# A change to a kernel

A Trainium2 kernel in Tile. Each change is traced through the code before it is run; then its result is given, and at the end why.

## The inputs

From the reference program:

~~~python
D_MODEL = 1024
BATCH = 1
SEQ = 1024
DEPTH = 1
EPS = 1e-6
CHUNK = 128
GM_GROUPS = 8
GM_GROUP_DIM = 64
GM_WIDTH = GM_GROUPS * GM_GROUP_DIM
WINDOW = 128
Q_HEADS = 8
KV_HEADS = 2
Q_PER_KV = Q_HEADS // KV_HEADS
HEAD_DIM = 64
ATTN_WIDTH = Q_HEADS * HEAD_DIM
KV_WIDTH = KV_HEADS * HEAD_DIM
REL_BUCKETS = 32
REL_MAX_EXACT = REL_BUCKETS // 2
REL_MAX_DIST = 128
N_GROUPS_MOE = 4
EXPERTS_PER_GROUP = 4
N_EXPERTS = N_GROUPS_MOE * EXPERTS_PER_GROUP
TOP_K = 2
EXPERT_FF = 512
MASK_VALUE = -1e30
SPLIT_SIZES = (GM_WIDTH, GM_WIDTH, ATTN_WIDTH, KV_WIDTH, KV_WIDTH, D_MODEL, D_MODEL)
SPLIT_POINTS = tuple(int(v) for v in np.cumsum(SPLIT_SIZES)[:-1])
IN_WIDTH = int(sum(SPLIT_SIZES))
kernel_name = "hybrid_gmlp_swa_sink_hiermoe_block"
_drawn_inputs = setup_inputs
def setup_inputs(seed: int = 0) -> dict:
    key = jax.random.key(seed)
    ks = jax.random.split(key, 20)
    f32 = jnp.float32
    nrm = lambda k, shape, scale: jax.random.normal(k, shape, f32) * scale
    L = DEPTH
    return {
        "x": jax.random.normal(ks[0], (BATCH, SEQ, D_MODEL), f32),
        "attn_norm_g": 1.0 + nrm(ks[1], (L, D_MODEL), 0.02),
        "w_in": nrm(ks[2], (L, D_MODEL, IN_WIDTH), D_MODEL ** -0.5),
        "gm_v_norm_g": 1.0 + nrm(ks[3], (L, GM_WIDTH), 0.02),
        "gm_w_spatial": nrm(ks[4], (L, GM_GROUPS, CHUNK, CHUNK), CHUNK ** -0.5),
        "gm_b_spatial": 1.0 + nrm(ks[5], (L, GM_GROUPS, CHUNK), 0.02),
        "attn_sinks": nrm(ks[6], (L, Q_HEADS), 0.5),
        "rel_bias": nrm(ks[7], (REL_BUCKETS, Q_HEADS), 0.5),
        "w_proj_a": nrm(ks[8], (L, GM_WIDTH, D_MODEL), GM_WIDTH ** -0.5),
        "w_proj_b": nrm(ks[9], (L, ATTN_WIDTH, D_MODEL), ATTN_WIDTH ** -0.5),
        "w_out": nrm(ks[10], (L, D_MODEL, D_MODEL), D_MODEL ** -0.5),
        "ffn_norm_g": 1.0 + nrm(ks[11], (L, D_MODEL), 0.02),
        "router_group_w": nrm(ks[12], (L, D_MODEL, N_GROUPS_MOE), D_MODEL ** -0.5),
        "router_group_b": nrm(ks[13], (L, N_GROUPS_MOE), 0.01),
        "router_expert_w": nrm(ks[14], (L, N_GROUPS_MOE, D_MODEL, EXPERTS_PER_GROUP), D_MODEL ** -0.5),
        "router_expert_b": nrm(ks[15], (L, N_GROUPS_MOE, EXPERTS_PER_GROUP), 0.01),
        "expert_w_gate": nrm(ks[16], (L, N_EXPERTS, D_MODEL, EXPERT_FF), D_MODEL ** -0.5),
        "expert_w_up": nrm(ks[17], (L, N_EXPERTS, D_MODEL, EXPERT_FF), D_MODEL ** -0.5),
        "expert_w_down": nrm(ks[18], (L, N_EXPERTS, EXPERT_FF, D_MODEL), EXPERT_FF ** -0.5),
        "final_norm_g": 1.0 + nrm(ks[19], (D_MODEL,), 0.02),
    }
def setup_inputs(seed=0):
    import zlib
    import numpy as np
    out = dict(_drawn_inputs(seed))
    spreads = {}
    factors = {'attn_norm_g': 2.819,
     'gm_v_norm_g': 25.859,
     'gm_b_spatial': 14.624,
     'attn_sinks': 49.842,
     'router_group_b': 42.664,
     'router_expert_b': 64.0,
     'final_norm_g': 8.038,
     'ffn_norm_g': 8.0}
    for name, (base, spread) in spreads.items():
        noise = np.random.default_rng([zlib.crc32(name.encode()), seed]).standard_normal(out[name].shape)
        drawn = base * np.exp(spread * noise) if base else spread * noise
        out[name] = __import__('jax').numpy.asarray(drawn.astype(out[name].dtype))
    for name, factor in factors.items():
        out[name] = (out[name] * factor).astype(out[name].dtype)
    return out
~~~

## The kernel

This version passes the check below. Parts that the changes do not touch are left out, as marked.

~~~python
import math
from contextlib import ExitStack
import concourse.bass as bass
import concourse.tile as tile
from concourse import mybir
from concourse._compat import with_exitstack
from concourse.masks import make_identity
F32 = mybir.dt.float32
F32R = mybir.dt.float32r
BF16 = mybir.dt.bfloat16
I32 = mybir.dt.int32
AF = mybir.ActivationFunctionType
# ... lines 13 to 16 left out
P = 128
# ... lines 18 to 22 left out
HT = 4
HS = HT * P
NH = 8
HD = 64
# ... lines 27 to 80 left out
):
# ... lines 82 to 91 left out
    dram = ctx.enter_context(tc.tile_pool(name="dram", bufs=1, space=DRAM))
# ... lines 93 to 95 left out
    const = ctx.enter_context(tc.tile_pool(name="const", bufs=1))
    small = ctx.enter_context(tc.tile_pool(name="small", bufs=2))
    rawp = ctx.enter_context(tc.tile_pool(name="rawp", bufs=3))
    ringp = ctx.enter_context(tc.tile_pool(name="ringp", bufs=5))
    t4 = ctx.enter_context(tc.tile_pool(name="t4", bufs=6))
    slots = ctx.enter_context(tc.tile_pool(name="slots", bufs=12))
    ps = ctx.enter_context(tc.tile_pool(name="ps", bufs=1, space=PSUM))
    def tmp4(shape, dt, name):
        t = t4.tile([P, XW], F32, tag="t4", name=name)
        n = math.prod(shape[1:])
        v = t[0 : shape[0], 0:n]
        if dt != F32:
            v = v.bitcast(dt)
        if len(shape) > 2:
            names = " ".join("abc"[: len(shape) - 1])
            v = v.rearrange(
# ... lines 112 to 119 stand in the diff
        return ps.tile([P, 512], F32, tag="mm", bufs=4, name=name)
    def ps_tp(name):
        return ps.tile([P, 512], F32, tag="tp", bufs=2, name=name)
    def ps_sc(name):
        return ps.tile([P, 512], F32, tag="sc", bufs=2, name=name)
    ident = const.tile([P, P], F32, name="ident")
    make_identity(nc, ident)
    def split_hi_lo(hi, lo, src, scale=None):
        if scale is None:
            nc.scalar.activation(hi, src, AF.Copy)
            nc.vector.tensor_tensor(lo, src, hi, ALU.subtract)
        else:
            nc.scalar.activation(hi, src, AF.Copy, scale=scale)
            nc.vector.scalar_tensor_tensor(lo, src, scale, hi, ALU.mult, ALU.subtract)
    def granule(name, srcs, lo=nc.vector):
        raw = rawp.tile([P, 1024], F32, tag="raw", name=f"raw_{name}")
# ... lines 136 to 138 left out
        nc.scalar.activation(w[:, 0, :], raw, AF.Copy)
        lo.tensor_tensor(w[:, 1, :], raw, w[:, 0, :], ALU.subtract)
        return w
    def mm3(acc, lhi, llo, rhi, rlo, start, stop):
        nc.tensor.matmul(acc, lhi, rhi, start=start, stop=False)
        nc.tensor.matmul(acc, lhi, rlo, start=False, stop=False)
        nc.tensor.matmul(acc, llo, rhi, start=False, stop=stop)
    def rsqrt_steps(dst, src, n, name):
        y = small.tile([P, n], I32, tag=f"rs_y{n}", name=f"{name}_y")
        yield nc.vector.tensor_scalar(y, src.bitcast(I32), -0.5, RSQRT_SEED, ALU.mult, ALU.add)
        z = y[:].bitcast(F32)
        for i, c2 in enumerate(RSQRT_C2):
            t = small.tile([P, n], F32, tag=f"rs_t{n}", name=f"{name}_t{i}")
# ... lines 152 to 157 left out
            if i < 2:
                nxt = small.tile([P, n], F32, tag=f"rs_n{n}", name=f"{name}_n{i}")[:]
            yield nc.vector.scalar_tensor_tensor(nxt, t, -3.0 * c2, z, ALU.add, ALU.mult)
            z = nxt
    def rsqrt(*args):
        for _ in rsqrt_steps(*args):
            pass
    def rms_rstd(src, junk, name):
        ssq = small.tile([P, 1], F32, tag="ssq", name=f"{name}_ssq")
        nc.scalar.activation(junk, src, AF.Square, accum_out=ssq)
        ms = small.tile([P, 1], F32, tag="ms", name=f"{name}_ms")
        nc.vector.tensor_scalar(ms, ssq, 1.0 / D, EPS, ALU.mult, ALU.add)
        rstd = small.tile([P, 1], F32, tag="rstd", name=f"{name}_rstd")
        rsqrt(rstd[:], ms[:], 1, name)
        return rstd
    first_rows_of = [0, CAP]
    def first_row(p):
        if p == len(first_rows_of):
            first_rows_of.append(
# ... lines 177 to 182 left out
    class Granules:
# ... lines 184 to 192 left out
        def load(self, g):
# ... lines 194 to 196 left out
            if g >= 12 and g % 9 in (3, 4):
                raw = moe.tile([P, 1024], F32, tag="raw", name=f"raw_e{g}")[:]
            elif g < 6 or 9 <= g < 12 or g >= 12 and g % 9 in (0, 1, 2):
                raw = rawp.tile([P, 1024], F32, tag="raw", name=f"raw_e{g}")[:]
            else:
                raw = tmp4([P, 1024], F32, f"raw_e{g}")
            for view, src in self.srcs(g):
                nc.sync.dma_start(view(raw), src)
            self.raw.append(raw)
        def take(self, g):
# ... lines 207 to 209 left out
            else:
                w = slot8([P, 2, 1024], F32R, f"w_e{g}")
            self.split_tiles.append(w)
        def fill(self, g, pool_lo=(), later=None):
            w, k = self.split_tiles[g], g % 12
            raw, hi, low = self.raw[g], w[:, 0, :], w[:, 1, :]
            if k < KT:
                f = g2T[:, k : k + 1]
                nc.scalar.activation(hi, raw, AF.Copy, scale=f)
                def lo():
                    nc.vector.scalar_tensor_tensor(low, raw, f, hi, ALU.mult, ALU.subtract)
            else:
                nc.scalar.activation(hi, raw, AF.Copy)
                eng = nc.gpsimd if k in pool_lo else nc.vector
                def lo():
                    eng.tensor_tensor(low, raw, hi, ALU.subtract)
            if later is None:
                lo()
            else:
                later.append(lo)
        def split(self, g, *args, **kw):
# ... lines 231 to 233 left out
            self.fill(g, *args, **kw)
# ... lines 235 to 257 left out
    def setup_consts():
# ... lines 259 to 271 left out
        slot = tmp4([P, P], I32, "slot")
        nc.gpsimd.iota(slot, pattern=[[1, P]], base=0, channel_multiplier=0)
# ... lines 274 to 280 left out
    desc4 = misc[:, 0:4]
    ebase = misc[:, 16:32]
    rank_at = misc[:, 32:48]
    ones_b = const.tile([P, P], BF16, name="ones_b")
    up_b = const.tile([P, P], BF16, name="up_b")
    g2T = const.tile([P, KT], F32, name="g2T")
    ids = const.tile([P, NT], I32, name="ids")
    islot = const.tile([P, P], BF16, name="islot")
    iotas = const.tile([P, 2], F32, name="iotas")
    iota_p, iota_h = iotas[:, 0:1], iotas[:, 1:2]
    ecum = const.tile([P, NE], BF16, name="ecum")
    cnt_i = const.tile([P, NE], I32, name="cnt_i")
    dup_i = const.tile([P, NE], I32, name="dup_i")
    dup2_i = const.tile([P, NE], I32, name="dup2_i")
    start_i = const.tile([P, NE], I32, name="start_i")
    base_i = const.tile([P, NE], I32, name="base_i")
# ... lines 297 to 304 stand in the diff
            nc.scalar.dma_start(rb, rel_bias)
            bk = tmp4([32, 384], F32, "bk")
            nc.scalar.dma_start(bk, c_bucket)
            mrow = tmp4([NH, 384], F32, "mrow")
            nc.scalar.dma_start(mrow, c_maskrow.partition_broadcast(NH))
            pb = ps_sc("ps_bias")
            nc.tensor.matmul(pb[0:NH, 0:384], rb, bk, start=True, stop=True)
            nc.vector.tensor_tensor(mrow, pb[0:NH, 0:384], mrow, ALU.add)
            nc.scalar.dma_start(bias_d, mrow)
            rs = []
            for hh in range(2):
                r = tmp4([P, 4, 2 * P], F32, f"r{hh}")
                nc.scalar.dma_start(
                    r, dram_ap(bias_d[:], hh * 4 * 384, [[1, P], [384, 4], [1, 2 * P]])
                )
                rs.append(r)
            return rs
        def reverse_bias(rs):
            nc.gpsimd.tensor_scalar(nsinks, sinks, -1.0, None, ALU.mult)
            anti = tmp4([P, P], F32, "anti")
# ... lines 325 to 329 left out
            for hh, r in enumerate(rs):
                for j in range(2):
# ... lines 332 to 336 left out
                    nc.scalar.activation(
                        bias[:, 4 * hh + 2 * j : 4 * hh + 2 * j + 2, :].rearrange("p a b -> p (a b)"),
                        pr, AF.Copy,
                    )
        def setup_ws(hf):
            wsT = slot8([P, 2, NG, P], F32R, f"wsT_{hf}")
            for hh in range(2):
                w = tmp4([P, 4, P], F32, f"ws{hh}_{hf}")
# ... lines 345 to 351 left out
                pt = ps_tp(f"ps_ws{hh}_{hf}")
                for g in range(4):
                    nc.tensor.transpose(pt[:, g * P : (g + 1) * P], w[:, g, :], ident)
                sl = slice(4 * hh, 4 * hh + 4)
                split_hi_lo(
                    wsT[:, 0, sl, :].rearrange("p g t -> p (g t)"),
                    wsT[:, 1, sl, :].rearrange("p g t -> p (g t)"), pt,
                )
            return wsT
        def load_gB(src, name):
            g = tmp4([P, D], F32, name)
            nc.scalar.dma_start(g, src.partition_broadcast(P))
            return g
        def proj_T(acc, w, xh):
            for k in range(KT):
                mm3(
                    acc, w[:, 0, k, :], w[:, 1, k, :], xh[0][k // 4][:, k % 4, :], xh[1][k // 4][:, k % 4, :],
# ... lines 369 to 386 left out
        def proj_rows(acc, lhi, llo, gs):
            for k in range(KT):
                g = gs[k // 2]
                mm3(acc, lhi(k), llo(k), g[:, 0, k % 2, :], g[:, 1, k % 2, :], k == 0, k == KT - 1)
        def normed_input(hf, got):
            n0 = hf * HT
            xts = {}
            def load(i):
                xts[i] = tmp4([P, D], F32, f"x_{n0 + i}")
# ... lines 396 to 398 left out
            xh = [
                [slot8([P, 4, HS], F32R, f"xh{i}{q}_{hf}") for q in range(2)] for i in range(2)
            ]
            got["xh"] = xh
            for i in range(HT):
                n = n0 + i
                xn = tmp4([P, D], F32, f"xn_{n}")
                rstd = rms_rstd(xts[i], xn, f"n1_{n}")
                nc.vector.scalar_tensor_tensor(xn, xts[i], rstd, gB1, ALU.mult, ALU.mult)
                if i + 1 < HT:
                    load(i + 1)
                yield
                for q in range(2):
                    pt = ps_tp(f"ps_x_{n}_{q}")
                    for k in range(4):
                        nc.tensor.transpose(
                            pt[:, k * P : (k + 1) * P], xn[:, (4 * q + k) * P : (4 * q + k + 1) * P], ident
                        )
                    sl = (slice(None), slice(None), slice(i * P, (i + 1) * P))
                    split_hi_lo(
                        xh[0][q][sl], xh[1][q][sl], pt[:].rearrange("p (k t) -> p k t", t=P)
                    )
                yield
            gmg = got["gmg"] = tmp4([P, GM], F32, f"gmg_{hf}")
            nc.scalar.dma_start(gmg, gm_v_norm_g[0].partition_broadcast(P))
        def first_input():
            got, gs = {}, []
            with tc.manual_schedule(
                engines={mybir.EngineType.SP, mybir.EngineType.Activation, mybir.EngineType.DVE}
            ):
                steps = normed_input(0, got)
                for lo in ((), (nc.vector,), (nc.gpsimd, nc.vector, nc.gpsimd)):
                    for eng in lo:
                        gs.append(row_granule("gv_0_", w_in, C_V, len(gs), eng))
                    next(steps)
                for _ in steps:
                    pass
            return got["xh"], got["gmg"], gs
        def second_input():
            got = {}
            for _ in normed_input(1, got):
                pass
# ... lines 441 to 446 stand in the diff
            for i in range(HT):
                acc = ps_mm(f"ps_gv_{hf}_{i}")
                proj_rows(
                    acc, lambda k: xh[0][k // 4][:, k % 4, tiles[i]],
                    lambda k: xh[1][k // 4][:, k % 4, tiles[i]], gs,
                )
                gv = tmp2(f"gv_{hf}_{i}")
                act = nc.scalar.activation(gv, acc, AF.Gelu_apprx_tanh)
                if hf == 0 and i == 0:
                    with tc.issue_after(act.ins):
                        load_consts()
                st = small.tile([P, 6], F32, tag="bst", name=f"bst_{hf}_{i}")
                nc.vector.bn_stats(st, gv)
                mv = small.tile([P, 2], F32, tag="mv", name=f"mv_{hf}_{i}")
                nc.vector.bn_aggr(mv, st)
                ve = small.tile([P, 1], F32, tag="ve", name=f"ve_{hf}_{i}")
                nc.vector.tensor_scalar(ve, mv[:, 1:2], EPS, None, ALU.add)
                rs = small.tile([P, 1], F32, tag="lnrs", name=f"lnrs_{hf}_{i}")
                rsqrt(rs[:], ve[:], 1, f"ln_{hf}_{i}")
# ... lines 466 to 479 stand in the diff
            vT = tmp2(f"vT_{hf}")
            nc.scalar.activation(vT, acc, AF.Copy)
# ... lines 482 to 491 stand in the diff
                     w_in[:, C_Q + (4 * g + c) * HD : C_Q + (4 * g + c + 1) * HD].rearrange(
                         "(k p) d -> p k d", p=P))
                    for g in range(2)
                ]
# ... lines 496 to 502 stand in the diff
            wsT = setup_ws(hf)
            sv = slot8([P, HT, GM], F32, f"sv_{hf}")
            for g2 in range(NG // 2):
                pp = ps_mm(f"ps_sv_{hf}_{g2}")
                for j in range(2):
                    g = 2 * g2 + j
                    dsl = slice(g * HD, (g + 1) * HD)
                    mm3(
                        pp[:, j * 256 : (j + 1) * 256], wsT[:, 0, g, :], wsT[:, 1, g, :],
                        vln[0][:, :, dsl], vln[1][:, :, dsl], True, True,
                    )
                for j in range(2):
                    g = 2 * g2 + j
                    nc.scalar.activation(
                        sv[:, :, g * HD : (g + 1) * HD],
                        pp[:, j * 256 : (j + 1) * 256].rearrange("p (c d) -> p c d", d=HD),
# ... lines 519 to 521 left out
            aT = [slot8([P, 4, HS], F32R, f"aT{i}_{hf}") for i in range(2)]
            for i in range(HT):
                acc = ps_mm(f"ps_gu_{hf}_{i}")
                proj_rows(
                    acc, lambda k: xh[0][k // 4][:, k % 4, tiles[i]],
                    lambda k: xh[1][k // 4][:, k % 4, tiles[i]], gs,
                )
                gu = tmp2(f"gu_{hf}_{i}")
                nc.scalar.activation(gu, acc, AF.Gelu_apprx_tanh)
                nc.vector.tensor_tensor(sv[:, i, :], sv[:, i, :], gu, ALU.mult)
                pt = ps_tp(f"ps_a_{hf}_{i}")
                for k in range(4):
                    nc.tensor.transpose(pt[:, k * P : (k + 1) * P], sv[:, i, k * P : (k + 1) * P], ident)
                sl = (slice(None), slice(None), tiles[i])
                split_hi_lo(aT[0][sl], aT[1][sl], pt[:].rearrange("p (k t) -> p k t", t=P))
            mg = [slot8([P, 4, HS], F32, f"mg{i}_{hf}") for i in range(2)]
            bT = [slot8([P, 4, HS], F32R, f"bT{i}_{hf}") for i in range(2)]
            def attn_probs(i, g):
                n = t0 + i
                full = n > 0
# ... lines 542 to 559 stand in the diff
                        nc.vector.tensor_tensor_reduce(
                            out=sc[:, c, 0:kw], in0=pp[:, c2 * 256 : c2 * 256 + kw],
                            in1=bias[:, h, b0 : b0 + kw], scale=-1.0, scalar=nsinks[:, h : h + 1],
                            op0=ALU.add, op1=ALU.min, accum_out=nm[:, c : c + 1],
                        )
                        nc.scalar.activation(
                            sc[:, c, 0:kw], sc[:, c, 0:kw], AF.Exp, bias=nm[:, c : c + 1], scale=-1.0,
                            accum_out=den[:, c : c + 1],
                        )
                es = small.tile([P, 4], F32, tag="es", name=f"es_{n}_{g}")
                nc.vector.tensor_tensor(es, nm, sinks[:, 4 * g : 4 * g + 4], ALU.add)
                nc.scalar.activation(es, es, AF.Exp)
                nc.vector.tensor_tensor(den, den, es, ALU.add)
                rden = small.tile([P, 4], F32, tag="rden", name=f"rden_{n}_{g}")
                nc.vector.reciprocal(rden, den)
                for c in range(4):
                    nc.vector.tensor_scalar(
                        sc[:, c, 0:kw], sc[:, c, 0:kw], rden[:, c : c + 1], None, ALU.mult
                    )
# ... lines 579 to 585 stand in the diff
                    pt = ps_tp(f"ps_pt_{n}_{g}_{kb}")
                    for c in range(4):
                        nc.tensor.transpose(
                            pt[:, c * P : (c + 1) * P], sc[:, c, kb * P : (kb + 1) * P], ident
                        )
# ... lines 591 to 604 stand in the diff
                proj_T(acc, w, xh)
                th = tmp2(f"th{br}{j}_{hf}")
                return th, nc.scalar.activation(th, acc, AF.Tanh, scale=0.5)
            def proj(br, j, wp, srcT):
                acc = ps_mm(f"ps_p{br}{j}_{hf}")
                pc = slice((j % 2) * P, (j % 2 + 1) * P)
                for k in range(4):
                    mm3(
                        acc, wp[:, 0, k, pc], wp[:, 1, k, pc], srcT[0][:, k, :], srcT[1][:, k, :],
                        k == 0, k == 3,
                    )
                return acc
            def wp_granule(br, j):
                cs = slice(j * P, (j + 2) * P)
                if br == "a":
                    srcs = [(lambda r: r[:].rearrange("p (k c) -> p k c", c=2 * P),
                             w_proj_a[:, cs].rearrange("(k p) c -> p k c", p=P))]
                else:
                    srcs = [
                        (lambda r, g=g: r[g * HD : (g + 1) * HD, :].rearrange("p (k c) -> p k c", c=2 * P),
                         w_proj_b[g * 256 : (g + 1) * 256, cs].rearrange("(k p) c -> p k c", p=HD))
# ... lines 626 to 628 left out
            chains = [(i, g) for i in range(HT) for g in range(2)]
            live = []
            for j in range(KT):
                live.append((*chains[j], attn_probs(*chains[j])))
# ... lines 633 to 638 left out
                acc = proj("a", j, wp, aT)
                nc.vector.scalar_tensor_tensor(mg[j // 4][:, j % 4, :], th, 1.0, acc, ALU.add, ALU.mult)
# ... lines 641 to 644 left out
            for j in range(KT):
                if j + 1 < KT:
                    ths.append(gate("b", j + 1, C_GB)[0])
                if j == 0:
                    attn_values(*live.pop(0))
                th = ths[j]
                if j % 2 == 0:
                    wp = wp_granule("b", j)
                if j % 4 == 0:
                    ms.append([slot8([P, 4, HS], F32R, f"ms{j}{i}_{hf}") for i in range(2)])
                acc = proj("b", j, wp, bT)
                dst = mg[j // 4][:, j % 4, :]
                nc.vector.scalar_tensor_tensor(th, th, 1.0, acc, ALU.add, ALU.mult)
                nc.vector.tensor_tensor(dst, dst, th, ALU.add)
                split_hi_lo(ms[-1][0][:, j % 4, :], ms[-1][1][:, j % 4, :], dst, scale=0.5)
            hs = [slot8([P, 2, D], F32, f"h{i}_{hf}") for i in range(2)]
            for i in range(HT):
# ... lines 662 to 668 stand in the diff
                    acc = ps_mm(f"ps_o_{hf}_{nh}_{i}")
                    proj_rows(
                        acc, lambda k: ms[k // 4][0][:, k % 4, tiles[i]],
                        lambda k: ms[k // 4][1][:, k % 4, tiles[i]], gs,
                    )
                    h = hs[i // 2][:, i % 2, nh * 512 : (nh + 1) * 512]
                    nc.vector.tensor_tensor(h, acc, h, ALU.add)
                    last = hf == 1 and nh == 1
                    if last and i < 2:
                        granules.split(2 * i)
                        granules.split(2 * i + 1)
                    if last and i == HT - 1:
                        for g in range(4, 12):
                            granules.load(g)
                        region.enter_context(
                            tc.manual_schedule(
# ... lines 685 to 688 left out
                    routed = {i: i for i in range(HT)} if hf == 1 else {1: 0, 3: 2}
                    if nh == 0 or i not in routed:
                        nc.vector.tensor_copy(lg[:, nh, i, :], pl)
                    else:
                        first = routed[i]
                        steps = route(
                            t0 + first, [hs[t // 2][:, t % 2, :] for t in range(first, i + 1)],
                            ssq[:, :, first : i + 1], lg[:, :, first : i + 1, :], pl,
                        )
                        if last and i == HT - 2:
# ... lines 699 to 701 left out
                        else:
                            both = [waiting, steps] if last and i == HT - 1 else [steps]
# ... lines 704 to 708 left out
        def logits(n, nh, h, ssq):
            junk = tmp2(f"junk_{n}_{nh}")
            nc.scalar.activation(junk, h, AF.Square, accum_out=ssq)
            pt = ps_tp(f"ps_h_{n}_{nh}")
            for k in range(4):
                nc.tensor.transpose(pt[:, k * P : (k + 1) * P], h[:, k * P : (k + 1) * P], ident)
            hT = tmp2(f"hT_{n}_{nh}")
            nc.scalar.activation(hT, pt, AF.Copy)
# ... lines 717 to 723 left out
        def small_tile(shape, tag, n):
            return small.tile([P, *shape], F32, tag=tag, name=f"{tag}_{n}")
# ... lines 726 to 733 left out
        def first_max(mx, oh, vals, name):
            full = list(oh.shape)
            tag = "g" if name[0] == "g" else "e"
            wide = (slice(None),) * (len(full) - 1) + (None,)
            t = small.tile(full, F32, tag=f"ft_{tag}", name=f"ft_{name}")
            r = small.tile(full[:-1], F32, tag=f"fr_{tag}", name=f"fr_{name}")
            d = desc4[(slice(None),) + (None,) * (len(full) - 2) + (slice(None),)].to_broadcast(full)
# ... lines 741 to 745 left out
        def place(i, hl, oh):
            if i == 0:
                xlate.extend(ps_mm(f"ps_late_{nh}") for nh in range(2))
            for nh in range(2):
                cs = slice(nh * 512, (nh + 1) * 512)
# ... lines 751 to 754 left out
        def route(n, hs, ssq, lg, pl):
            T = len(hs)
# ... lines 757 to 761 left out
            rstd = small_tile([T], "rstd2", n)
            yield from rsqrt_steps(rstd[:], ms[:], T, f"n2_{n}")
# ... lines 764 to 767 left out
            for i, h in enumerate(hs):
                row, r = tmp4([P, XW], F32, f"row_{n + i}"), rstd[:, i : i + 1]
                rows.append(row)
                if n + i in LATE:
                    hl = slot8([P, 2, D], F32R, f"hl_{n + i}")
                    nc.scalar.activation(hl[:, 0, :], h, AF.Copy, scale=r)
                nc.scalar.activation(row[:, 0:D], h, AF.Copy, scale=r)
                if n + i in LATE:
                    oh = small.tile([P, P], F32R, tag="place", name=f"place_{n}")
                    late.append((hl, oh))
                    for nh in range(2):
                        cs = slice(nh * 512, (nh + 1) * 512)
                        nc.gpsimd.tensor_tensor(hl[:, 1, cs], row[:, cs], hl[:, 0, cs], ALU.subtract)
# ... lines 781 to 785 left out
            for i in range(T):
                r = rstd[:, i : i + 1]
                if i < T - 1:
                    nc.vector.tensor_tensor(l[:, i, :], lg[:, 0, i, :], lg[:, 1, i, :], ALU.add)
                    a, b = l[:, i, :], rbias
                else:
                    nc.vector.scalar_tensor_tensor(
                        l[:, i, :], lg[:, 0, i, :], r, rbias, ALU.mult, ALU.add
                    )
                    a, b = pl, l[:, i, :]
                for dst, c in ((elv[:, i, :], slice(4, 20)), (gl[:, i, :], slice(0, 4))):
# ... lines 797 to 803 left out
            eb = small.tile([P, T, NE], BF16, tag="eb", name=f"eb_{n}")
# ... lines 805 to 807 left out
            if n == NT - 1:
                counts.append(ps_sc("ps_cnt")[:, 0:NE])
# ... lines 810 to 837 left out
            def weights():
                yield nc.vector.tensor_tensor(
                    ge, gl, gm[:, :, None].to_broadcast([P, T, 4]), ALU.subtract
# ... lines 841 to 844 left out
                yield nc.vector.tensor_tensor(dv, v2, v1, ALU.subtract)
# ... lines 846 to 856 left out
            si = small.tile([P, 2, T], I32, tag="si", name=f"si_{n}")
# ... lines 858 to 887 left out
            if n == LATE[0]:
                xearly.append(slot8([P, 2, D], F32, "xearly")[:, 0, :])
                nc.gpsimd.dma_start(xearly[0], xs_d[0:P, 0:D])
            for i in range(T):
                for j in range(2):
# ... lines 893 to 901 left out
                    puts.append(put)
        def clear_queues(j):
            if j == 0:
                zero = tmp4([P, XW], F32, "zero")
                nc.gpsimd.memset(zero, 0.0)
                nc.gpsimd.memset(zero[:, D + 4 : D + 5].bitcast(I32), NOWHERE)
                zeros.append(zero)
            for e in (2 * j, 2 * j + 1):
                nc.scalar.dma_start(xs_d[e * CAP : e * CAP + P, :], zeros[0])
        zeros = []
        puts = []
        late = []
        counts = []
        xearly = []
        xlate = []
        one = small.tile([P, 1], F32, tag="one", bufs=1, name="one")
        nc.gpsimd.memset(one, 1.0)
        nc.scalar.activation(one, one, AF.Square)
        half(1, *half(0, *first_input()))
        pc = counts[0]
        cnt = small_tile([NE], "sp", "cnt")
        nc.vector.tensor_copy(cnt, pc)
        nc.vector.tensor_copy(cnt_i[:, 0:2], pc[:, 0:2])
        for nh in range(2):
# ... lines 926 to 934 stand in the diff
        def inner(v):
            return v[:, None, :].to_broadcast([P, NE, NE])
        def outer(v):
            return v[:, :, None].to_broadcast([P, NE, NE])
        key = row_tile([NE], "rk", "key")
        nc.vector.scalar_tensor_tensor(key, cnt, float(NE * CAP), ebase, ALU.mult, ALU.subtract)
        for e in range(2):
            nc.vector.memset(key[:, e : e + 1], float((4 - e) * S * NE * CAP))
        big = square_tile("big")
        nc.vector.tensor_tensor(big, inner(key), outer(key), ALU.is_gt)
        rank = row_tile([NE], "el", "rank")
        nc.vector.tensor_reduce(rank, big, AX.X, ALU.add)
        at = square_tile("at")
        nc.vector.tensor_tensor(at, inner(rank), outer(rank_at), ALU.is_equal)
        base = row_tile([NE], "cw", "base")
        nc.vector.tensor_tensor(big, at, inner(ebase), ALU.mult)
# ... lines 951 to 959 left out
        place_tables(slice(2, NE), base)
        yield
    def place_tables(ps, base):
        n = ps.stop - ps.start
        cn = cnt[:, ps]
        st = small.tile([P, n], F32, tag="el2", name=f"st_{n}")
        nc.vector.tensor_scalar(st, cn, float(-P), 0.0, ALU.add, ALU.max)
        nc.vector.tensor_tensor(start_i[:, ps], st, base[:, ps], ALU.add)
        dup = small.tile([P, n], F32, tag="oh1", name=f"dup_{n}")
        nc.vector.tensor_scalar(dup, cn, float(P - 1), None, ALU.add)
        up = small.tile([P, n], I32, tag="oh2", name=f"up_{n}")
        nc.vector.tensor_copy(up, dup)
        nc.vector.tensor_scalar(up, up, 7, 7, ALU.logical_shift_right, ALU.logical_shift_left)
        nc.vector.tensor_tensor(dup, up, cn, ALU.subtract)
        for rows, to in ((iota_p, dup_i), (iota_h, dup2_i)):
            far = small.tile([P, n], F32, tag="oh2", name=f"far_{n}")
            nc.vector.tensor_scalar(far, dup, rows, float(NOWHERE), ALU.is_gt, ALU.mult)
            nc.vector.tensor_copy(to[:, ps], far)
    def load_x(src, name, tag="t4", **kw):
        if tag == "t4":
            xt = tmp4([P, XW], F32, f"xt_{name}")
        elif tag == "s8":
            xt = slot8([P, 2 * D], F32, f"xt_{name}")[:, 0:XW]
        else:
            xt = moe.tile([P, XW], F32, tag=tag, bufs=1, name=f"xt_{name}")
        nc.sync.dma_start(xt, src, **kw)
        return xt
    def transpose_x(xt, name, first=4, meta_src=None, xT=None):
        if xT is None:
            xT = slot8([P, 2, KT, P], F32R, f"xT_{name}")
        meta = moe.tile([P, 8], F32, tag="meta", bufs=4, name=f"meta_{name}")
# ... lines 991 to 995 left out
        for q in range(2):
            pt = ps_tp(f"ps_xT_{name}_{q}")
            for k in range(4):
                nc.tensor.transpose(
                    pt[:, k * P : (k + 1) * P], xt[:, (4 * q + k) * P : (4 * q + k + 1) * P], ident
                )
            pts.append(pt[:].rearrange("p (k t) -> p k t", t=P))
        pieces = [(0, first), (first, 4), (4, 8)] if first < 4 else [(0, 4), (4, 8)]
        for k0, k1 in pieces:
            split_hi_lo(
                xT[:, 0, k0:k1, :], xT[:, 1, k0:k1, :], pts[k0 // 4][:, k0 % 4 : k0 % 4 + k1 - k0, :]
            )
        return xT, meta
    def gate_up_of(xT, e, accs):
# ... lines 1010 to 1013 left out
        def gate_up(f, k):
            fs = slice(f * 256, (f + 1) * 256)
            mm3(
# ... lines 1017 to 1021 left out
        xT, meta, e, dup, name, at=None, keep=False, bank=ps_mm, bank_T=ps_sc, accs=None, done=0
    ):
        at = at or (lambda step: None)
        dn = granules.split_tiles[12 * e + KT : 12 * e + 12]
        hT = moe.tile([P, 2, FK, P], F32R, tag="hT", bufs=1, name=f"hT_{name}")
        accs = accs or [bank(f"ps_gu_{name}_{f}") for f in range(2)]
        gate_up = gate_up_of(xT, e, accs)
        def hidden(f):
            hid = moe.tile([P, 256], F32, tag="hid", name=f"hid_{name}_{f}")
# ... lines 1031 to 1033 left out
        def hidden_T(f, hid):
            pt = bank_T(f"ps_hT_{name}_{f}")
            for k in range(2):
                nc.tensor.transpose(pt[:, k * P : (k + 1) * P], hid[:, k * P : (k + 1) * P], ident)
            ks = slice(2 * f, 2 * f + 2)
            split_hi_lo(
                hT[:, 0, ks, :], hT[:, 1, ks, :], pt[:, 0 : 2 * P].rearrange("p (k t) -> p k t", t=P)
# ... lines 1041 to 1058 left out
        cw, parts = moe.tile([P, 1], F32, tag="cw", name=f"cw_{name}"), small.tile([P, 4], F32, tag="es")
        nc.vector.tensor_tensor_reduce(
            out=parts, in0=meta[:, 0:4], in1=own[:, e, :], scale=1.0, scalar=0.0,
# ... lines 1062 to 1086 left out
        yt = moe.tile([P, XW], F32, tag="yt", bufs=1, name=f"yt_{name}")[:, 0:D]
        nc.scalar.activation(yt[:, 0:512], ys[0], AF.Copy, scale=cw)
        nc.vector.tensor_scalar(yt[:, 512:D], ys[1], cw, None, ALU.mult)
        if dup is not None:
            idx_t = moe.tile([P, 1], I32, tag="idx", name=f"idx_{name}")
# ... lines 1092 to 1099 left out
    def last_rows(e):
# ... lines 1101 to 1105 left out
        meta = moe.tile([P, 8], F32, tag="meta2", bufs=1, name=f"meta2_{e}")
        for part in (slice(0, H), slice(H, P)):
            nc.sync.dma_start(meta[part], xs_d[bass.ds(start + H, H), D:XW], cond=n > P)
        return n, load_x(xs_d[bass.ds(start, P), :], f"{e}l", cond=n > P), meta
    def half_tile(xt, xT, meta, e, name, fill):
# ... lines 1111 to 1113 left out
        hi, lo = slice(0, H), slice(H, P)
        pt = ps_tp(f"ps_xT_{name}")
        for k in range(KT):
            nc.tensor.transpose(pt[:, k * H : (k + 1) * H], xt[lo, k * P : (k + 1) * P], ident[lo, lo])
        xT = xT[:, 0]
        ptk = pt[:].rearrange("p (k t) -> p k t", t=H)
        for ks in (slice(0, 2), slice(2, KT)):
            split_hi_lo(xT[:, ks, hi], xT[:, ks, lo], ptk[:, ks, :])
        fill(0)
        cw = moe.tile([P, 1], F32, tag="cw", name=f"cw_{name}")
        parts = small.tile([P, 4], F32, tag="es", name=f"own_{name}")
        nc.vector.tensor_tensor_reduce(
            out=parts, in0=meta[:, 0:4], in1=own[:, e, :], scale=1.0, scalar=0.0,
            op0=ALU.mult, op1=ALU.add, accum_out=cw,
        )
        idx = moe.tile([P, 1], I32, tag="idx", name=f"idx_{name}")
        nc.gpsimd.tensor_tensor(idx, meta[:, 4:5].bitcast(I32), dup2_i[:, e : e + 1], ALU.add)
        hT = moe.tile([P, 2, FK, P], F32R, tag="hT", bufs=1, name=f"hT_{name}")[:, 0]
# ... lines 1132 to 1138 left out
        def hidden(f):
            low = tmp2(f"low_{name}_{f}")[hi]
            nc.scalar.activation(low, accs[f][lo], AF.Copy)
            hid = moe.tile([P, 256], F32, tag="hid", name=f"hid_{name}_{f}")[hi]
# ... lines 1143 to 1147 left out
        def hidden_T(f, hid):
            pt = ps_tp(f"ps_hT_{name}_{f}")[:, 0:P]
            for k in range(2):
                nc.tensor.transpose(
                    pt[:, k * H : (k + 1) * H], hid[:, k * P : (k + 1) * P], ident[hi, hi]
                )
            ks = slice(2 * f, 2 * f + 2)
            split_hi_lo(hT[:, ks, hi], hT[:, ks, lo], pt.rearrange("p (k t) -> p k t", t=H))
# ... lines 1156 to 1176 left out
        yt = moe.tile([P, XW], F32, tag="yt", bufs=1, name=f"yt_{name}")[hi, 0:D]
        for nh in range(2):
            cs = slice(nh * 512, (nh + 1) * 512)
            low = tmp2(f"ylow_{name}_{nh}")[hi]
            nc.scalar.activation(low, ys[nh][lo], AF.Copy, scale=cw[lo])
# ... lines 1182 to 1186 left out
    def more_tiles(e, n, xlast, mlast, fill, first):
        banks = {"bank": ps_sc, "bank_T": ps_tp}
        xT = slot8([P, 2, KT, P], F32R, f"xT_{e}l")
# ... lines 1190 to 1234 left out
    place_tables(slice(0, 2), ebase)
# ... lines 1236 to 1273 left out
    fj = slot8([P, 2, D], F32, "fj")
    fgB, junk = fj[:, 0, :], fj[:, 1, :]
    nc.sync.dma_start(fgB, final_norm_g.partition_broadcast(P))
    def token_rows(meta, dup, name, tag="raw"):
        idx = meta[:, 4:5].bitcast(I32)
        if dup is not None:
            idx_t = moe.tile([P, 1], I32, tag="idx", name=f"idx_{name}")
            nc.gpsimd.tensor_tensor(idx_t, idx, dup, ALU.add)
            idx = idx_t[:]
        if tag == "s8":
            hr = slot8([P, 2, D], F32, f"hr_{name}")[:, 0, :]
        else:
            hr = moe.tile([P, D], F32, tag=tag, name=f"hr_{name}")[:]
        nc.gpsimd.memset(hr, 0.0)
        nc.gpsimd.indirect_dma_start(
            out=hr, out_offset=None, in_=h_d[:],
            in_offset=bass.IndirectOffsetOnAxis(ap=idx, axis=0),
            bounds_check=S - 1, oob_is_err=False,
        )
# ... lines 1293 to 1299 stand in the diff
        nc.vector.scalar_tensor_tensor(row, row, rstd, g, ALU.mult, ALU.mult)
    def add_rows(ys, cw, rows, name):
        ssq = small.tile([P, 2], F32, tag="nm", name=f"ssqf_{name}")
        for nh in range(2):
            cs = slice(nh * 512, (nh + 1) * 512)
            nc.vector.scalar_tensor_tensor(rows[:, cs], ys[nh], cw, rows[:, cs], ALU.mult, ALU.add)
            nc.scalar.activation(junk[:, cs], rows[:, cs], AF.Square, accum_out=ssq[:, nh : nh + 1])
        return ssq
    puts = []
    def put(rows, idx):
        p = nc.gpsimd.indirect_dma_start(
            out=out, out_offset=bass.IndirectOffsetOnAxis(ap=idx, axis=0),
            in_=rows, in_offset=None, bounds_check=S - 1, oob_is_err=False,
        )
        for before in puts:
            tc.declare_no_dep(p.ins, before.ins, reason="an expert has a token once")
        puts.append(p)
    def finish(rows, ssq, idx, name, also=()):
        lo, hi = slice(0, 512), slice(512, D)
        nc.gpsimd.tensor_tensor(rows[:, hi], rows[:, hi], fgB[:, hi], ALU.mult)
        for other in also:
            put(*other)
        nc.vector.tensor_tensor(ssq[:, 0:1], ssq[:, 0:1], ssq[:, 1:2], ALU.add)
        rstd = final_rstd(ssq[:, 0:1], 1, name)
        final_scale(rows[:, lo], rstd, fgB[:, lo])
        nc.scalar.activation(rows[:, hi], rows[:, hi], AF.Copy, scale=rstd)
# ... lines 1326 to 1328 left out
    for m in range(NT):
        if m < 3:
            h = rawp.tile([P, 1024], F32, tag="raw", name=f"hb_{m}")[:]
        else:
            h = tmp4([P, D], F32, f"hb_{m}")
        nc.sync.dma_start(h, h_d[m * P : (m + 1) * P, :])
        hb.append(h)
    ssqs = [small.tile([P, 5 - g], F32, tag="ssq4", name=f"ssqf_{g}") for g in range(2)]
    def squares(m):
        nc.scalar.activation(junk, hb[m], AF.Square, accum_out=ssqs[m // 4][:, m % 4 : m % 4 + 1])
    def all_rows(ys, cw, rows, name):
        rstd = []
        def scale(m):
            r = rstd[m // 4][:, m % 4 : m % 4 + 1]
            if m in (1, 3, 7):
                nc.scalar.activation(hb[m], hb[m], AF.Copy, scale=r)
# ... lines 1345 to 1352 left out
        rstd.append(final_rstd(ssqs[0], 5, f"{name}0"))
        yield
        for m in range(4):
            scale(m)
# ... lines 1357 to 1363 left out
        rstd.append(final_rstd(ssqs[1], 4, f"{name}1"))
        yield
        scale(4)
        scale(5)
        yield
        scale(6)
        scale(7)
        final_scale(rows, rstd[0][:, 4:5], fgB)
# ... lines 1372 to 1379 left out
    other = ps_sc, ps_tp
    ys, cw = expert_tile(xT, meta, e, None, f"{e}", early_squares, keep=True)
    with tc.If(n > P):
# ... lines 1383 to 1389 left out
        ys_l, cw_l = expert_tile(xl, ml, e, None, f"{e}l", beside, True, *other)
# ... lines 1391 to 1393 left out
        with tc.If(n > 2 * P):
            with tc.For_i(1, (n - 1) // P, 1) as j:
# ... lines 1396 to 1401 left out
                ys_m, cw_m = expert_tile(xm, mm, e, None, f"{e}m", None, True, *other)
                finish(rows_m, add_rows(ys_m, cw_m, rows_m, f"{e}m"), idx_m, f"{e}m")
    with tc.If(n <= P):
        for _ in all_rows(ys, cw, rows, f"{e}b"):
# ... lines 1406 to 1430 left out
def kernel(**inputs):
# ... lines 1432 to 1439 left out
    for name in _INS + _CONSTS:
        a = _np.ascontiguousarray(inputs[name] if name in inputs else consts[name])
        arrays[f"in_{name}_dram"] = a
        args.append(nc.dram_tensor(f"in_{name}_dram", a.shape, _mybir.dt.from_np(a.dtype), kind="ExternalInput").ap())
    for i, (shape, dtype) in enumerate(_OUTS):
        dt = _mybir.dt.from_np(_np.dtype(dtype))
        args.append(nc.dram_tensor(f"out_{i}_dram", shape, dt, kind="ExternalOutput").ap())
# ... lines 1447 to 1451 left out
~~~

## The check

Each version is built for the chip and then run in the instruction-level simulator with its race detector on. The run must end, and the outputs must be finite and agree with the reference within bounds. A version can fail by a data race, a semaphore race, a deadlock, NaN or inf, wrong values, a read of memory that it has not written, or a refusal by the build. The simulator fills memory that was never written with NaN and refuses most reads of bytes that still belong to an earlier tile. Tile gives a tile its slot at its first write; tiles of one tag take their slots in the order in which the code first writes them, while other ready work may be reordered; a deadlock over slots is found when the kernel is built.

## Change 1, to the kernel above

~~~diff
--- before.py
+++ after.py
@@ -112,8 +112,9 @@
                 f"p ({names}) -> p {names}", **dict(zip("abc", shape[1:]))
             )
         return v
+    t2_pool = []
     def tmp2(name):
-        return t4.tile([P, 512], F32, tag="t2", bufs=3, name=name)
+        return t2_pool[-1].tile([P, 512], F32, tag="t2", bufs=len(t2_pool) + 1, name=name)
     def slot8(shape, dt, name):
         return slots.tile(shape, dt, tag="s8", name=name)
     def ps_mm(name):
@@ -297,8 +298,10 @@
     own = const.tile([P, NE, 4], F32, name="own")
     with ExitStack() as dctx:
         dense = dctx.enter_context(tc.tile_pool(name="dense", bufs=1))
-        kT = dense.tile([P, 2, 5 * P], F32R, name="kT")
-        vt = dense.tile([P, 2, 5, P], F32R, name="vt")
+        t2_pool.append(dense)
+        k2 = [dense.tile([P, 5 * P], F32R, name=f"k2{g}") for g in range(2)]
+        klo = dense.tile([P, 5 * P], F32R, name="klo")
+        vt = dense.tile([P, 5, 2, P], F32R, name="vt")
         bias = dense.tile([P, NH, 2 * P], F32, name="bias")
         def setup_bias():
             rb = small.tile([32, NH], F32, tag="rb", bufs=1, name="rb")
@@ -441,6 +444,7 @@
             return got["xh"], got["gmg"], None
         def half(hf, xh, gmg, gs):
             t0 = hf * HT
+            halves = [slice(0, HD), slice(HD, P)]
             tiles = [slice(i * P, (i + 1) * P) for i in range(HT)]
             gs = gs or row_granules(f"gv_{hf}_", w_in, C_V)
             vln = [slot8([P, HT, GM], F32R, f"vln{i}_{hf}") for i in range(2)]
@@ -466,14 +470,21 @@
                 nc.vector.scalar_tensor_tensor(gv, gv, mv[:, 0:1], gmg, ALU.subtract, ALU.mult)
                 split_hi_lo(vln[0][:, i, :], vln[1][:, i, :], gv, scale=rs[:, 0:1])
             rs = setup_bias() if hf == 0 else None
-            qT = [slot8([P, 4, HS], F32R, f"qT{i}_{hf}") for i in range(2)]
+            qS = [slot8([P, 4, HS], F32R, f"qS{g}_{hf}") for g in range(2)]
             if hf > 0:
-                nc.scalar.activation(kT[:, :, 0:P], kT[:, :, 4 * P : 5 * P], AF.Copy)
-                nc.scalar.activation(vt[:, :, 0, :], vt[:, :, 4, :], AF.Copy)
+                for t in (*k2, klo):
+                    nc.scalar.activation(t[:, 0:P], t[:, 4 * P : 5 * P], AF.Copy)
+                nc.scalar.activation(vt[:, 0], vt[:, 4], AF.Copy)
             w = col_granule(f"k_{hf}", C_K)
             acc = ps_mm(f"ps_k_{hf}")
             proj_T(acc, w, xh)
-            split_hi_lo(kT[:, 0, P : 5 * P], kT[:, 1, P : 5 * P], acc)
+            for g in range(2):
+                gp = halves[g]
+                nc.scalar.activation(k2[g][gp, P : 5 * P], acc[gp], AF.Copy)
+                nc.vector.tensor_tensor(
+                    klo[gp, P : 5 * P], acc[gp], k2[g][gp, P : 5 * P], ALU.subtract
+                )
+                nc.scalar.activation(k2[g][halves[1 - g], P : 5 * P], acc[gp], AF.Copy)
             w = col_granule(f"v_{hf}", C_VV)
             acc = ps_mm(f"ps_v_{hf}")
             proj_T(acc, w, xh)
@@ -482,10 +493,11 @@
             pt = ps_tp(f"ps_vt_{hf}")
             for i in range(HT):
                 nc.tensor.transpose(pt[:, i * P : (i + 1) * P], vT[:, i * P : (i + 1) * P], ident)
-            split_hi_lo(
-                vt[:, 0, 1:5, :].rearrange("p t d -> p (t d)"),
-                vt[:, 1, 1:5, :].rearrange("p t d -> p (t d)"), pt,
-            )
+            for g in range(2):
+                split_hi_lo(
+                    vt[:, 1:5, g, halves[g]], vt[:, 1:5, g, halves[1 - g]],
+                    pt[:].rearrange("p (t d) -> p t d", d=P)[:, :, halves[g]],
+                )
             for c in range(4):
                 raw_cols = [
                     (lambda r, g=g: r[:].rearrange("p (k g d) -> p k g d", g=2, d=HD)[:, :, g, :],
@@ -496,7 +508,11 @@
                 w = granule(f"q{c}_{hf}", raw_cols)[:].rearrange("p s (k c) -> p s k c", c=P)
                 acc = ps_mm(f"ps_q{c}_{hf}")
                 proj_T(acc, w, xh)
-                split_hi_lo(qT[0][:, c, :], qT[1][:, c, :], acc, scale=HD ** -0.5)
+                for g in range(2):
+                    split_hi_lo(
+                        qS[g][halves[g], c, :], qS[g][halves[1 - g], c, :], acc[halves[g]],
+                        scale=HD ** -0.5,
+                    )
             if hf == 0:
                 reverse_bias(rs)
                 setup_consts()
@@ -542,18 +558,16 @@
                 kw = 2 * P if full else P
                 k0 = i * P if full else P
                 b0 = 0 if full else P
-                gp = slice(g * HD, (g + 1) * HD)
+                gp = halves[g]
                 sc = tmp4([P, 4, 2 * P], F32, f"sc_{n}_{g}")
                 nm = small.tile([P, 4], F32, tag="nm", name=f"nm_{n}_{g}")
                 den = small.tile([P, 4], F32, tag="den", name=f"den_{n}_{g}")
                 for j in range(2):
                     pp = ps_sc(f"ps_s_{n}_{g}_{j}")
                     for c2 in range(2):
-                        mm3(
-                            pp[:, c2 * 256 : c2 * 256 + kw],
-                            qT[0][gp, 2 * j + c2, tiles[i]], qT[1][gp, 2 * j + c2, tiles[i]],
-                            kT[gp, 0, k0 : k0 + kw], kT[gp, 1, k0 : k0 + kw], True, True,
-                        )
+                        q, o = qS[g][:, 2 * j + c2, tiles[i]], pp[:, c2 * 256 : c2 * 256 + kw]
+                        nc.tensor.matmul(o, q, k2[g][:, k0 : k0 + kw], start=True, stop=False)
+                        nc.tensor.matmul(o, q[gp], klo[gp, k0 : k0 + kw], start=False, stop=True)
                     for c2 in range(2):
                         c = 2 * j + c2
                         h = 4 * g + c
@@ -579,7 +593,7 @@
                 return sc
             def attn_values(i, g, sc):
                 n = t0 + i
-                gp = slice(g * HD, (g + 1) * HD)
+                gp, other = halves[g], halves[1 - g]
                 nk = 2 if n > 0 else 1
                 pv = ps_mm(f"ps_pv_{n}_{g}")
                 for kb in range(nk):
@@ -591,14 +605,16 @@
                     pT = tmp4([P, 2, 512], F32R, f"pT_{n}_{g}_{kb}")
                     split_hi_lo(pT[:, 0, :], pT[:, 1, :], pt)
                     vb = i + kb + (2 - nk)
-                    mm3(
-                        pv, vt[:, 0, vb, :], vt[:, 1, vb, :], pT[:, 0, :], pT[:, 1, :],
-                        kb == 0, kb == nk - 1,
-                    )
-                split_hi_lo(
-                    bT[0][gp, :, tiles[i]], bT[1][gp, :, tiles[i]],
-                    pv[gp, :].rearrange("p (c t) -> p c t", t=P),
-                )
+                    for part in range(2):
+                        nc.tensor.matmul(
+                            pv, vt[:, vb, g, :], pT[:, part, :],
+                            start=kb + part == 0, stop=kb == nk - 1 and part == 1,
+                        )
+                b = tmp4([P, 4, P], F32, f"b_{n}_{g}")[gp]
+                pv = pv[:].rearrange("p (c t) -> p c t", t=P)
+                nc.scalar.activation(b, pv[other], AF.Copy)
+                nc.vector.tensor_tensor(b, pv[gp], b, ALU.add)
+                split_hi_lo(bT[0][gp, :, tiles[i]], bT[1][gp, :, tiles[i]], b)
             def gate(br, j, c_gate):
                 w = col_granule(f"g{br}{j}_{hf}", c_gate + j * P)
                 acc = ps_mm(f"ps_g{br}{j}_{hf}")
@@ -662,7 +678,7 @@
                 nc.sync.dma_start(hs[i // 2][:, i % 2, :], x[(t0 + i) * P : (t0 + i + 1) * P, :])
             xh_next = None
             ssq = small.tile([P, 2, HT], F32, tag="ssq4", name=f"ssq4_{hf}")
-            lg = small.tile([P, 2, HT, 20], F32, tag="lg", name=f"lg_{hf}")
+            lg = small.tile([P, 2, HT, 20], F32, tag="lg", bufs=1, name=f"lg_{hf}")
             for nh in range(2):
                 gs = row_granules(f"wo{nh}_{hf}_", w_out, nh * 512)
                 for i in range(HT):
@@ -926,9 +942,10 @@
             cs = slice(nh * 512, (nh + 1) * 512)
             nc.vector.tensor_tensor(xearly[0][:, cs], xlate[nh], xearly[0][:, cs], ALU.add)
     moe = ctx.enter_context(tc.tile_pool(name="moe", bufs=2))
+    t2_pool.append(moe)
     def order_experts():
         def square_tile(name):
-            t = t4.tile([P, 512], F32, tag="t2", bufs=3, name=name)
+            t = tmp2(name)
             return t[:, 0 : NE * NE].rearrange("p (a b) -> p a b", b=NE)
         def row_tile(shape, tag, n):
             return small.tile([P, *shape], F32, tag=tag, name=f"{tag}_{n}")
@@ -1293,7 +1310,7 @@
         return hr, idx
     def final_rstd(ssq, n, name):
         nc.vector.tensor_scalar(ssq, ssq, 1.0 / D, EPS, ALU.mult, ALU.add)
-        rstd = small.tile([P, n], F32, tag="lg", name=f"rstdf_{name}")
+        rstd = small.tile([P, n], F32, tag="lg", bufs=1, name=f"rstdf_{name}")
         rsqrt(rstd[:], ssq[:], n, f"n3_{name}")
         return rstd
     def final_scale(row, rstd, g):
~~~

### Trace

1. The diff, in order.
 - `tmp2` takes tag `t2` from `t2_pool[-1]`, with 2 buffers in `dense` and 3 once `moe` is appended.
 - `kT` becomes `k2[0]`, `k2[1]` and `klo`, each [P, 640]. `vt` becomes [P, 5, 2, P].
 - `halves` names partitions 0:64 and 64:128.
 - `qT` becomes `qS[g]`. The carry copies, K split, V split and Q split change with it.
 - Scores take two matmuls instead of three, in the `sc` banks.
 - Values take two matmuls per key block in an `mm` bank, then a fold of the two halves through a new `t4` tile `b`.
 - Tag `lg` drops to one buffer, for the logits and for `rstdf`.
 - `square_tile` calls `tmp2`.

2. Are all rows of K written before they are read? For g=0, `k2[0][0:64, P:5P]` takes acc rows 0:64. The last activation puts the same rows into 64:128. For g=1 the halves swap. `klo[gp]` is filled by both trips, so all 128 rows are present. In half 0, tile n=0 has `k0 = P` and `kw = P`, so columns 0:P are not read. At i=1, k0=128 and kw=256 give columns 128:384, all written. In half 1, the copies from columns 512:640 fill columns 0:128 before the new K overwrites its source, and Tile tracks that WAR. At i=3, k0=384 and the read ends at 640. The ranges close.

3. Is the score algebra whole? `qS[g]` has the high part in `halves[g]` and the low part in the other half, both at columns `c, :`. Against `k2[g]`, contraction over 128 rows gives qhi·khi + qlo·khi. The second matmul, `q[gp]` with `klo[gp]`, adds qhi·klo. These are exactly the old three terms. The scale 1/8 is applied to both parts. The start flag at c2=1 clears bits in the bank, but the group for c2=0 has already ended and its data stays.

4. Are the shifted writes legal? The low Q part reads `acc[halves[g]]` in PSUM and its high part in SBUF at the same start partition, and writes the other half. Only the output moves. `half_tile` does the same with `xT[:, ks, hi]` and `xT[:, ks, lo]`. The Trainium skill's VectorE page gives the hang rule for two SBUF inputs in different quadrants; here one input is PSUM. The K low part likewise pairs one PSUM input with one SBUF input at the same partitions.

5. A 128-row matmul is followed by a 64-row matmul into one bank. Could they be concurrent row tiles? The skill's PSUM page warns of writes from different row tiles of one tiling mode. Here the first uses every row group, which includes those of the second, so they are not disjoint row tiles. MATMULs start and complete in program order by the TensorE page. Nothing printed makes a collision of it.

6. V. `pt` viewed as [P, 4, 128] and sliced by `halves[g]` gives [P, 4, 64], equal to both destinations. For g=0, columns 0:64 are high and 64:128 low; g=1 mirrors them. The carry `vt[:, 0]` from `vt[:, 4]` is [P, 2, 128] on both sides. For n=0, nk=1 and vb=1, so the unwritten block 0 is skipped. In half 1 at i=0, vb is 0 then 1. At i=3, vb is 3 then 4.

7. Value flags: with nk=2 the (kb, part) order is (0,0) start, (0,1), (1,0), (1,1) stop. With nk=1 it is start then stop. Rows gp of `pv` hold vhi·(phi+plo), and the other rows hold vlo·(phi+plo). Their sum has the old terms plus vlo·plo, which is a slightly more exact result.

8. The fold: `activation(b, pv[other])` writes [64, 4, 128] at gp. Then the VectorE add has one PSUM input and `b` at gp. The final subtract has two SBUF inputs, `b` and `bT[0]`, both starting at gp, so the quadrants match. `b` has 512 elements per row, inside XW.

9. Does `b` block tag `t4`, with 6 slots? In the printed part the prefetched `sc` tiles are about two and the `pT` tiles of one call at most two. `b` waits on older matmuls, which need no younger slot. No cycle is seen. Lines 633 to 638 are left out.

10. Two `t2` slots in `dense`: in loop b, `th` j is live while gate j+1 writes a second one. Gate j+2 is coded after the last use of `th` j, so two suffice. `gv`, `gu`, `junk` and `hT` are each consumed near their creation. `tmp2` is first called inside `half`, after `dense` is appended, and `moe` is appended after the dense work.

11. Space per partition in the dense phase: K adds 7680 − 5120 = 2560; `t2` goes from 6144 to 4096, a change of −2048; `lg` saves 2·4·20·4 = 640. The net is 2560 − 2048 − 640 = −128 bytes. `vt` stays at 5120. In the moe phase `t2` keeps 6144 bytes and `lg` saves 640. The total does not grow.

12. `lg` with one buffer: `lg_0` is consumed by `route` in half 0 before `lg_1` is first written in code order. In `all_rows`, `rstd.append(final_rstd(ssqs[0], 5, ...))` takes the only slot. Then `final_rstd(ssqs[1], 4, ...)` needs it, while `final_scale(rows, rstd[0][:, 4:5], fgB)` is coded later and still reads the first. Is this a slot cycle? That reader needs only `rows`, `rstd[0]` and `fgB`. Column 4 of `ssqs[0]` is presumably the sum of squares for `rows`, so `rows` would be final before `rstd[0]` exists. The read is then ready and does not depend on `rstd[1]`. Tile may reorder ready work, issue it first, release the slot and then let the second be written. Only a fixed VectorE order over this block would close a cycle. A `manual_schedule` region is opened in `half`, and the printed lines do not show where it ends.

13. `finish` uses one `rstd` at a time and is coded with its reader next to it. `square_tile` still has three buffers from `moe`, and its view of 256 elements is unchanged.

14. Weighing: the arithmetic, partitions, initialisation and space close. The riskiest new access is the late read of `rstd[0]` past a one-slot allocation. It is closed by the independence of `final_scale(rows, rstd[0][:, 4:5], fgB)` from `rstd[1]`, provided that VectorE order is not fixed there. The forecast is a pass, with a build-time slot deadlock as the main alternative.

Verdict before the run: it passes the check (chance of passing: 60 in 100).

### Result

The version deadlocked.

~~~text
DeadlockException: Deadlock detected!
Tile rstdf_15a1_20288 (needed by I-20304, InstTensorScalarPtr from kernel.py::161) is waiting for a slot of tag 'lg' of pool 'small' (bufs=1); all of that tag's slots are held by rstdf_15a0_20207.
If the tiles on a line above must be live at the same time, raise bufs= for their tag or give some of them another tag.
  line 1464, in kernel: with _tile.TileContext(nc) as tc:
~~~

## Trying a fix

The message says `rstdf_15a1_20288` waits for the only slot of tag `lg`, held by `rstdf_15a0_20207`. The waiting I-20304 at line 161 is the write `scalar_tensor_tensor(nxt, ...)` in `rsqrt_steps`. In `all_rows`, `final_rstd(ssqs[0], 5, ...)` makes the holder and `final_rstd(ssqs[1], 4, ...)` the waiter, but `final_scale(rows, rstd[0][:, 4:5], fgB)` reads the holder later. That reader is a VectorE instruction behind the waiting write, likely in a fixed order, so step 12's reordering did not rescue it. `bufs=1` in `final_rstd` set this off. One repair is to supply two slots for these tiles. A tag of their own does so and keeps the 640 bytes that one logits buffer saves; `lg_0` and `lg_1` do not overlap in the printed code.

~~~diff
--- before.py
+++ after.py
@@ -1311,5 +1311,5 @@
     def final_rstd(ssq, n, name):
         nc.vector.tensor_scalar(ssq, ssq, 1.0 / D, EPS, ALU.mult, ALU.add)
-        rstd = small.tile([P, n], F32, tag="lg", bufs=1, name=f"rstdf_{name}")
+        rstd = small.tile([P, n], F32, tag="rstdf", name=f"rstdf_{name}")
         rsqrt(rstd[:], ssq[:], n, f"n3_{name}")
         return rstd
~~~

Pool `small` gives tag `rstdf` its default two buffers, the count these tiles had before the change, so both results can live together. The widest tile has 5 values, 20 bytes, padded to 32; two slots cost 64 bytes per partition. The dense-phase change moves from −128 to −64 bytes, so space should still close. The remaining risk is a numeric or race fault in the attention rewrite, which the build deadlock kept from running. Chance of passing: 85 in 100.

The patched version passed the check.

The run confirms that a second slot for the `rstdf` tiles removes the deadlock and that nothing else in the change fails the check; the patched version was not run on a chip. It does not test the hedged fixed VectorE order, a guess at left-out lines. The patch cures the fault and adds no order. It gives up 64 of the bytes saved. The printed lines show another place to mend, which was not tried: `final_scale(rows, rstd[0][:, 4:5], fgB)` could be coded before the second `final_rstd`.

## Why change 1 failed

The deciding rule is the checker's: a tile gets its slot at its first write and keeps it until its accessors are done. Before the change, tag `lg` took the two buffers that pool `small` gives by default, so the older result could wait for its late reader while the newer one was written. With one buffer, the code order asks for two live values in one slot.

On a chip. The build stops while the instructions are being ordered, so no program exists and nothing reaches a chip.

The trace in hindsight. Step 12 found the pair that the message names and the likely reader, then closed the question wrongly. It said that the reader "is then ready" and that Tile "may reorder ready work". Reordering was open only if VectorE order was not fixed there. Readiness rested on "Column 4 of `ssqs[0]` is presumably the sum of squares for `rows`", and free order on a schedule that the step itself could not see.

What the printed code did show is that `rstd` is a list whose entry 0 is read after entry 1 is appended. Step 14 carried the assumption into the forecast, though it kept this deadlock as the alternative.

Of `all_rows`, step 12 read only the body. The one printed call passes `f"{e}b"`; the message names `15a`, whose call is not printed. Step 4 cites `half_tile` wrongly: in `xT[:, ks, hi]` and `xT[:, ks, lo]` the halves are columns, so nothing moves between partitions there. A printed write in `half_tile` that does move partitions is `nc.scalar.activation(low, accs[f][lo], AF.Copy)`, whose output is sliced by `hi`. That slip did not decide the result. Step 11's sum recounts correctly, and the patched version still leaves the dense phase 64 bytes per partition below the version before the change.

To carry over. When a tag is cut to N buffers, list every tile written under it in order, and look for a use of a tile coded after the first write of the tile N places later. If there is one on an engine whose order is fixed, or may be, do not count on the scheduler moving that use forward.
